# A change to a kernel

A Trainium2 kernel in raw Bass. Each change is traced through the code before it is run; then its result is given, and at the end why.

## The inputs

From the reference program:

~~~python
D_MODEL = 1024
BATCH = 1
SEQ = 1024
DEPTH = 1
DEC_BATCH = 1
DEC_SEQ = 512
PAST_LEN = 128
HEAD_DIM = 64
NA_HEADS = 8
WG_HEADS = 8
WG_KV_HEADS = 2
WG_GROUP = WG_HEADS // WG_KV_HEADS
NA_WIDTH = NA_HEADS * HEAD_DIM
WG_WIDTH = WG_HEADS * HEAD_DIM
WG_KV_WIDTH = WG_KV_HEADS * HEAD_DIM
MIX_WIDTH = NA_WIDTH + WG_WIDTH
IN_WIDTH = 3 * NA_WIDTH + WG_WIDTH + 2 * WG_KV_WIDTH
D_FF = -(-8 * D_MODEL // (3 * 256)) * 256
GRID_W = 64
NA_WIN_ROWS = 8
NA_WIN_COLS = 16
N_META = 16
WINDOW = 128
BLOCK = 128
T5_BUCKETS = 32
T5_MAX_DIST = 128
EPS = 1e-6
NEG_INF = -1e30
SPLITS = (NA_WIDTH, 2 * NA_WIDTH, 3 * NA_WIDTH, 3 * NA_WIDTH + WG_WIDTH,
          3 * NA_WIDTH + WG_WIDTH + WG_KV_WIDTH)
kernel_name = "hybrid_na_swa_encoder"
_drawn_inputs = setup_inputs
def setup_inputs(seed: int = 0) -> dict:
    key = jax.random.key(seed)
    ks = jax.random.split(key, 20)
    f32 = jnp.float32
    def nrm(k, shape, scale):
        return jax.random.normal(k, shape, f32) * scale
    def gain(k, shape):
        return 1.0 + 0.02 * jax.random.normal(k, shape, f32)
    return {
        "x_prompt": nrm(ks[0], (BATCH, SEQ, D_MODEL), 1.0),
        "x_sample": nrm(ks[1], (DEC_BATCH, DEC_SEQ, D_MODEL), 1.0),
        "meta_tokens": nrm(ks[2], (N_META, D_MODEL), 1.0),
        "t5_table": nrm(ks[3], (T5_BUCKETS, WG_HEADS), 0.1),
        "norm1_g": gain(ks[4], (DEPTH, D_MODEL)),
        "w_in": nrm(ks[5], (DEPTH, D_MODEL, IN_WIDTH), D_MODEL ** -0.5),
        "qn_a_g": gain(ks[6], (DEPTH, HEAD_DIM)),
        "kn_a_g": gain(ks[7], (DEPTH, HEAD_DIM)),
        "rpb_a": nrm(ks[8], (DEPTH, NA_HEADS, 2 * NA_WIN_ROWS - 1, 2 * NA_WIN_COLS - 1), 0.1),
        "qn_b_g": gain(ks[9], (DEPTH, HEAD_DIM)),
        "kn_b_g": gain(ks[10], (DEPTH, HEAD_DIM)),
        "sink_b": nrm(ks[11], (DEPTH, WG_HEADS), 0.5),
        "outn_a_g": gain(ks[12], (DEPTH, NA_WIDTH)),
        "outn_b_g": gain(ks[13], (DEPTH, WG_WIDTH)),
        "w_out": nrm(ks[14], (DEPTH, MIX_WIDTH, D_MODEL), MIX_WIDTH ** -0.5),
        "norm2_g": gain(ks[15], (DEPTH, D_MODEL)),
        "w_gate": nrm(ks[16], (DEPTH, D_MODEL, D_FF), D_MODEL ** -0.5),
        "w_up": nrm(ks[17], (DEPTH, D_MODEL, D_FF), D_MODEL ** -0.5),
        "w_down": nrm(ks[18], (DEPTH, D_FF, D_MODEL), D_FF ** -0.5),
    }
def setup_inputs(seed=0):
    import zlib
    import numpy as np
    out = dict(_drawn_inputs(seed))
    spreads = {}
    factors = {'qn_a_g': 4.822,
     'kn_a_g': 5.285,
     'qn_b_g': 4.968,
     'kn_b_g': 4.933,
     'sink_b': 8.0,
     'outn_a_g': 15.765,
     'outn_b_g': 15.586,
     'norm2_g': 5.117,
     't5_table': 3.443,
     'rpb_a': 3.094}
    for name, (base, spread) in spreads.items():
        noise = np.random.default_rng([zlib.crc32(name.encode()), seed]).standard_normal(out[name].shape)
        drawn = base * np.exp(spread * noise) if base else spread * noise
        out[name] = __import__('jax').numpy.asarray(drawn.astype(out[name].dtype))
    for name, factor in factors.items():
        out[name] = (out[name] * factor).astype(out[name].dtype)
    return out
~~~

## The kernel

This version passes the check below. Parts that the changes do not touch are left out, as marked.

~~~python
from contextlib import ExitStack
import numpy as np
import concourse.bass as bass
from concourse import mybir
F32 = mybir.dt.float32
F32R = mybir.dt.float32r
ALU = mybir.AluOpType
ACT = mybir.ActivationFunctionType
P = 128
D = 1024
KT = D // P
SEG = 512
NSEG = 3
NA = 8
HD = 64
META = 16
# ... lines 17 to 46 left out
def hybrid_encoder_layer(nc, x_prompt, x_sample, meta_tokens, t5_table, norm1_g, w_in, qn_a_g, kn_a_g,
# ... lines 48 to 53 left out
    def at(name, shape, dtype, offset):
        size = 4
        for s in shape[1:]:
            size *= s
        assert offset % 32 == 0 and BASE + offset + size <= END, (name, offset, size)
        return nc.alloc_sbuf_tensor_at(name, list(shape), dtype, offset=BASE + offset)
    class Region:
        def __init__(self, offset):
            self.offset = offset
        def __call__(self, name, shape, dtype=F32):
            t = at(name, shape, dtype, self.offset)
# ... lines 65 to 70 left out
    ident = r("ident", [P, P])
# ... lines 72 to 83 left out
    qm = r("qm", [P, NSEG, KT, SEG])
    qm_at = [small + g * KT * SEG * 4 for g in range(NSEG)]
    spare = at("spare", [P, SLOTS, 2 * SEG], F32, r.offset)
# ... lines 87 to 113 left out
    raw = [s(f"raw{i}", [P, SEG + META]) for i in range(2)]
# ... lines 115 to 133 left out
    sq_kv = at("sq_kv", [P, SEG], F32, s.offset)
# ... lines 135 to 145 left out
    rt_kv = at("rt_kv", [P, SEG], F32, s.offset)
    rinv_q = s("rinv_q", [P, 2 * SEG])
    assert BASE + s.offset <= END
    s = Region(qm_at[2] + KT * SEG * 4)
    woh, wol = s("woh", [P, KT, D], F32R), s("wol", [P, KT, D], F32R)
    msh = [s(f"msh{i}", [P, KT, P], F32R) for i in range(2)]
    msl = [s(f"msl{i}", [P, KT, P], F32R) for i in range(2)]
    assert v_at + 3 * 10240 <= s.offset and s.offset + 2 * D * 4 <= v_at + 4 * 10240
    wo_early = [at(f"wo_early{k}", [P, D], F32, (early_at if k < 2 else s.offset) + k % 2 * D * 4)
                for k in range(4)]
# ... lines 156 to 161 stand in the diff
    y_at -= y_at % 32
    assert s.offset <= y_at
    y = at("y", [P, 12, D], F32, y_at)
    raw_at = y_at - KT * 2 * P * 4
    assert s.offset <= raw_at
    graw = at("graw", [P, KT, 2 * P], F32, raw_at)
    s = Region(qm_at[2] + KT * SEG * 4)
    mvh, mvl = s("mvh", [P, 7, 4, 2 * P], F32R), s("mvl", [P, 7, 4, 2 * P], F32R)
    sth, stl = s("sth", [P, 7, 4, P], F32R), s("stl", [P, 7, 4, P], F32R)
    draw0, dh0, dl0 = s("draw0", [P, D]), s("dh0", [P, D], F32R), s("dl0", [P, D], F32R)
    dl1_at = s.offset
    dl1 = s("dl1", [P, D], F32R)
    sum4 = s("sum4", [P, 4, P])
    assert s.offset <= raw_at
    s = Region(y_at + 4 * D * 4)
    uraw = s("uraw", [P, KT, 2 * P])
    t_at = s.offset
    act_f = s("act_f", [P, 2, SEG])
    acth, actl = s("acth", [P, 2, SEG], F32R), s("actl", [P, 2, SEG], F32R)
    e1, u2, u5 = (s(n, [P, 2 * P]) for n in ("e1", "u2", "u5"))
# ... lines 182 to 188 stand in the diff
    table_a = nc.dram_tensor("table_a", [2, 3, NA, P, WIN], F32, kind="Internal").ap()
    table_b = nc.dram_tensor("table_b", [3, NA, P, KEYS], F32, kind="Internal").ap()
    y_dram = nc.dram_tensor("y_dram", [8, P, D], F32, kind="Internal").ap()
    rt_dram = nc.dram_tensor("rt_dram", [16, 16, P], F32, kind="Internal").ap()
    ht_dram = nc.dram_tensor("ht_dram", [P, KT, SEG], F32, kind="Internal").ap()
    with ExitStack() as ctx:
        bank = [ctx.enter_context(nc.psum_tensor(f"bank{i}", [P, 512], F32)) for i in range(8)]
        def sem(name):
            return ctx.enter_context(nc.semaphore(name))
# ... lines 198 to 289 left out
        mix_add = sem("mix_add")
# ... lines 291 to 293 left out
        turned2_out = sem("turned2_out")
# ... lines 295 to 297 left out
        turned2 = sem("turned2")
# ... lines 299 to 306 left out
        act_lo = sem("act_lo")
        y_add = sem("y_add")
        y_spilled = [sem(f"y_spilled{i}") for i in range(4)]
        y_again = [sem(f"y_again{t}") for t in range(4)]
        stored = [sem(f"stored{t}") for t in range(4)]
        s_done = sem("s_done")
# ... lines 313 to 319 left out
        prod = sem("prod")
# ... lines 321 to 323 left out
        def wait(eng, s, v):
            if not isinstance(v, int) or v > 0:
                eng.wait_ge(s, v)
        def waits_apart(eng, *waits):
            for s, v in waits:
                wait(eng, s, v)
# ... lines 330 to 341 left out
        for i, name in enumerate(order):
# ... lines 343 to 365 left out
        def turn_banks(g):
            return (bank[6], bank[7]) if g == 0 else (bank[2], bank[3])
# ... lines 368 to 381 left out
        def units(g, kind, slot):
            if g == 0 and kind != "q":
                return [(0, SEG // 2, bank[slot], bank[4 + slot]),
                        (SEG // 2, SEG // 2 + META, bank[2 + slot], bank[5])]
            return [(0, SEG, bank[slot], bank[4 + slot])]
# ... lines 387 to 392 left out
        def v_turns(g, kind):
            v = raw[1]
            if kind == "kvb" or g == 2:
                return [(v[:, t * P:(t + 1) * P], P, bank[6], t * P) for t in range(4)]
            return [(v[:, t * 64:(t + 1) * 64], 64, bank[6 + t // 4], (t % 4) * P) for t in range(8)]
        def v_dests(g, kind, i):
            c = 8 if kind == "kvb" else i * 2
            out = []
            if kind == "kvb":
                t0 = 0 if g == 2 else 4 * g
                parts = [(bank[6], 0, P, t0)]
            elif g == 2:
                parts = [(bank[6], 0, P, 0)]
            else:
                parts = [(bank[6 + j], 64 * g, 64, 4 * j) for j in range(2)]
# ... lines 408 to 439 left out
        class Head:
# ... lines 441 to 461 left out
            def q_parts(self):
                out = []
                for j, g in enumerate(SEGS[self.seq]):
# ... lines 465 to 496 left out
            def o_bank(self, half):
                return bank[self.o_banks + half]
            def o_parts(self, half, part):
# ... lines 500 to 504 left out
                for j, g in enumerate(SEGS[self.seq]):
# ... lines 506 to 511 left out
            def scale_parts(self):
                out = []
                for j, g in enumerate(SEGS[self.seq]):
# ... lines 515 to 548 left out
        PASS = NF // 2
        LAST = NSEG * PASS
        def cycles(eng, body):
            for g in range(NSEG):
# ... lines 553 to 557 left out
        X, Y, Z, W = (bank[i][:, 0:2 * P] for i in (0, 1, 2, 3))
        SLOT_BANK = (X, Y, Z, X, W, Z, W)
        SLOT_FRESH = (0, 1, 2, 4, 5)
        A21_OR_S2, S1 = (bank[i][:, :].rearrange("p (k c) -> p k c", c=P) for i in (7, 6))
        S_NEEDED = {1: 4, 2: 3, 4: 2, 5: 4}
        ST_POOL = (0, 3, 4, 5, 6)
        T_NEEDED = {1: 4, 2: 4, 4: 6, 6: 8}
        def quarters(raw):
            return {(i, j): raw[:, 4 * j:4 * j + 4, P * i:P * i + P] for i in range(2) for j in range(2)}
        def standing(raw, i):
            a = quarters(raw)
# ... lines 569 to 571 left out
        def moving(g, i):
            t1, t2, t3, t4 = (t[:, :, :] for t in tsum[g])
# ... lines 574 to 577 left out
        DOWN_BANK = (bank[4], bank[5])
        def down_tiles(g, q):
            if q == PASS - 1 and g == NSEG - 1:
# ... lines 581 to 584 left out
        def _(sp):
# ... lines 586 to 614 left out
            def lay_out_a0(c):
                R, W = GEO["prompt"]
# ... lines 617 to 646 left out
            with nc.allow_non_contiguous_dma("bias rows of 31 and per-head gains"):
                sp.dma_start(ident[:, :], c_ident).then_inc(ident_in, 16)
# ... lines 649 to 651 left out
                for j, g_ in enumerate((qn_a_g, kn_a_g, qn_b_g, kn_b_g)):
# ... lines 653 to 657 left out
                for j, g_ in enumerate((outn_a_g, outn_b_g)):
# ... lines 659 to 673 left out
                for q, seq in enumerate(("prompt", "sample")):
                    R, W = GEO[seq]
# ... lines 676 to 700 left out
            def bias_load(h):
                H = Head(h)
                head = H.p * 2 + H.hh
                if H.group == "A":
                    if h % 16 == 0:
                        sp.wait_ge(table_a_out[h // 16], 16 * H.cols)
                    else:
                        wait(sp, bias_ready, max(H.rows_free, h // 16 * 16))
# ... lines 709 to 735 left out
            def lay_out_a1(c):
                R, W = GEO["sample"]
# ... lines 738 to 789 left out
            def ffn_load(raw, cols, s_in, c):
                sp.dma_start(raw[:, :, :], cols[:, :, bass.ds(c * 2 * P, 2 * P)]).then_inc(s_in, 16)
# ... lines 792 to 804 left out
            def ffn_cycle(c, g, q):
                last = q == PASS - 1 and g == NSEG - 1
                column = 0 if q == PASS - 1 else c - PASS * g + 1
                if not last:
                    sp.wait_ge(st_lo_pool, c * 10 + 5)
                    ffn_load(graw, gate_cols, gate_in, column)
# ... lines 811 to 816 left out
                if not last:
                    sp.wait_ge(st_lo_pool, c * 10 + 10)
                    ffn_load(uraw, up_cols, up_in, column)
                if q == 0 and g == 0:
                    sp.wait_ge(turned2, 24)
                    for i in (2, 3):
                        sp.wait_ge(y_spilled[i], 32)
# ... lines 824 to 836 left out
            ffn_load(graw, gate_cols, gate_in, 0)
            for t in range(4, 12):
                sp.wait_ge(mix_add, 2 * t + 2)
                sp.dma_start(y_dram[t - 4], y[:, t, :]).then_inc(y_spilled[(t - 4) // 2], 16)
                if t == 7:
                    sp.wait_ge(y_spilled[0], 32)
                    sp.wait_ge(xn2_done, 6)
                    ffn_load(uraw, up_cols, up_in, 0)
            cycles(sp, ffn_cycle)
            store_y(NSEG - 1)
            for t in range(4):
                sp.wait_ge(stored[t], 16 * NSEG)
        @blk.gpsimd
        def _(pool):
# ... lines 851 to 897 left out
            def meta_values(h):
                H = Head(h)
                wait(pool, o_done, H.bd_free // GROUP)
                for j, src in enumerate((vmh, vml)):
# ... lines 902 to 916 left out
            def keep_meta(g):
                pool.wait_ge(expd, GROUP * g + GROUP)
                wait(pool, m_turned, g - 1)
# ... lines 920 to 922 left out
            def attention(seq):
# ... lines 924 to 933 left out
                for h in range(first, end):
# ... lines 935 to 946 left out
                    if first < h < end - ahead:
                        pool.wait_ge(bias_ready, h + ahead + 1)
                        wait(pool, meta_kept, H.first // GROUP + 1 if H.nt > GROUP else 0)
# ... lines 950 to 978 left out
            def standing_low(n, raw, i):
                pool.wait_ge(st_hi, n * 7 + i + 1)
                pool.tensor_tensor(stl[:, i, :, :], standing(raw, i), f32(sth[:, i, :, :]), ALU.subtract
                                   ).then_inc(st_lo_pool, 1)
# ... lines 983 to 985 left out
                    pool.tensor_tensor(dl[j][:, :], draw[j][:, :], f32(dh[j][:, :]), ALU.subtract).then_inc(down_lo, 1)
            def ffn_cycle(c, g, q):
                if q != 0 or g:
                    down_low(c - 1)
                for i in ST_POOL:
                    standing_low(c * 2 + 1, uraw, i)
                if q != PASS - 1 or g != NSEG - 1:
                    for i in ST_POOL:
# ... lines 994 to 1000 stand in the diff
        @blk.scalar
        def _(act):
            def norm_root(m, rows, x):
                wait(act, ss_done, m)
                act.activation(junk1[0:rows], x, ACT.Square, accum_out=ssq[0:rows, m:m + 1]).then_inc(ss_done, 1)
                act.wait_ge(ss_done, m + 1)
                act.activation(rms[0:rows, m:m + 1], ssq[0:rows, m:m + 1], ACT.Sqrt, bias=eps[0:rows, :],
                               scale=1.0 / D).then_inc(rms_done, 1)
            def norm():
                tiles = norm_tiles()
                def evac(m, rows, c0):
                    for b in range(2):
                        act.wait_ge(turned, 2 * m + b + 1)
                        src = bank[2 * (m % 2) + b][:, 0:4 * rows].rearrange("p (k c) -> p k c", c=rows)
# ... lines 1015 to 1040 left out
            def take_out(g, H):
# ... lines 1042 to 1049 left out
                elif g:
                    act.wait_ge(*((normed, 13 * g) if slot == 0 else (v_turned, 5 * g)))
                if is_normed(H):
                    sq = squares(g, kind)[0]
                    for u0, w, b, _ in us:
                        act.activation(raw[slot][:, u0:u0 + w], b[:, 0:w], ACT.Copy)
# ... lines 1056 to 1060 left out
                for j, (_, _, b, _) in enumerate(us):
                    src, dst = b[:, 0:n], raw[1][:, j * n:(j + 1) * n]
                    if kind == "kv":
                        W, rows = (16 if g == 2 else 8), n // GRID
                        src = src.rearrange("p (r t c) -> p t r c", r=rows, c=W)
                        dst = raw[1][:, 0:SEG].rearrange("p (t r c) -> p t r c", r=8, c=W)
# ... lines 1067 to 1074 left out
            def root(g, H):
# ... lines 1076 to 1078 left out
                if kind == "q":
                    if H >= 2:
                        act.wait_ge(normed, normed_of(g, H - 2))
                    elif g:
                        wait(act, k_lo, 5 * g)
                else:
                    wait(act, k_lo, value_of(g, H) - 1)
# ... lines 1086 to 1089 left out
            def value_high(g, H):
# ... lines 1091 to 1094 left out
                if g == 0:
                    op = act.activation(vmh[:, (value_of(g, H) - 1) * P:value_of(g, H) * P], bank[5][:, 0:P],
# ... lines 1097 to 1123 left out
            def project(g):
                for H in range(18):
# ... lines 1126 to 1134 left out
                    elif g == 1:
# ... lines 1136 to 1146 left out
                    elif H >= 2 and half_step(H - 2)[0] != "q" and slot == 0:
                        key_high(g, H - 2)
                    elif g == 1 and H == 0:
# ... lines 1150 to 1166 left out
            def raise_p(n):
# ... lines 1168 to 1170 left out
                wait(act, pv_done, n // 2 - RING + 1)
                act.activation(turned_to(pth, n), bank[2 + n % 2][:, 0:k * P].rearrange("p (k c) -> p k c", c=P),
                               ACT.Copy).then_inc(p_hi, 1)
            def raise_meta(g):
                act.wait_ge(m_turned, g + 1)
                act.wait_ge(p_turned, min(GROUP * g + 6, 128 if g < 32 else 192))
                wait(act, o_done, g - 1)
                act.activation(pmhl[0:64, g % 2, :], bank[3][0:64, WIN:WIN + P], ACT.Copy).then_inc(m_hi, 1)
# ... lines 1179 to 1194 left out
            def attention(seq):
# ... lines 1196 to 1198 left out
                for n in range(n0, n1 + 8):
# ... lines 1200 to 1207 left out
                    if pair is not None:
# ... lines 1209 to 1211 left out
                        wait(act, rt_stored, 16 * pair)
                        act.activation(rt_sb[0:rows, :], bank[2][0:rows, WIN:WIN + P], ACT.Copy
# ... lines 1214 to 1249 left out
            def group_root(i, slot, first=False):
                act.wait_ge(o_ss, i * 2 + slot + 1)
                if not first:
                    act.wait_ge(mix_add, (i - 1) * 4 + slot * 2 + 2)
                act.activation(group_rms[slot][:, :], bank[6][:, 0:2], ACT.Sqrt, bias=eps[:, :], scale=2.0 / D
# ... lines 1255 to 1258 left out
            def mix_ss(i, slot, first=False):
                tile_ = i * 2 + slot
                act.wait_ge(mix_add, i * 4 + slot * 2 + 2)
                if not first:
                    act.wait_ge(y_root, tile_)
                act.activation(junk2[:, :], y[:, bass.ds(tile_, 1), :].rearrange("p o c -> p (o c)"), ACT.Square,
                               accum_out=ssq[:, bass.ds(tile_, 1)]).then_inc(y_ss, 1)
                act.wait_ge(y_ss, tile_ + 1)
                act.activation(rms[:, bass.ds(tile_, 1)], ssq[:, bass.ds(tile_, 1)], ACT.Sqrt, bias=eps[:, :],
                               scale=1.0 / D).then_inc(y_root, 1)
            def mix_out(i, slot):
                for b in range(2):
                    act.wait_ge(turned2, i * 4 + slot * 2 + b + 1)
                    act.activation(mix_tile(i, slot)[:, 4 * b:4 * b + 4, :],
                                   bank[4 + b][:, :].rearrange("p (k c) -> p k c", c=P), ACT.Copy
                                   ).then_inc(turned2_out, 1)
# ... lines 1275 to 1283 left out
            for slot in range(2):
                mix_split(1, slot)
                mix_group(1, slot)
                mix_ss(0, slot, slot == 0)
            act.wait_ge(o_scaled, 16)
            with act.Fori(2, 5) as i:
                for slot in range(2):
                    mix_split(i, slot)
                    mix_group(i, slot)
                    mix_ss(i - 1, slot)
                    mix_out(i - 2, slot)
            for slot in range(2):
                mix_split(5, slot)
                if slot == 0:
                    mix_group(5, 0)
                else:
                    group_square(5, 1)
# ... lines 1301 to 1309 stand in the diff
                if i in T_NEEDED:
                    act.wait_ge(t_done, 8 * g + T_NEEDED[i])
                wait(act, prod, 14 * PASS * g + i - 6)
                act.activation(mvh[:, i, :, :], moving(g, i), ACT.Copy).then_inc(mv_hi, 1)
            def block21(n, raw, s_in, c):
                act.wait_ge(s_in, (c + 1) * 16)
                wait(act, st_lo_dve, n * 2)
                act.activation(A21_OR_S2, quarters(raw)[1, 0], ACT.Copy).then_inc(a21_out, 1)
            def down_high(c):
                act.wait_ge(down_in, (c + 1) * 32)
                wait(act, down_mm, c * 8)
                for j in range(2):
                    act.activation(dh[j][:, :], draw[j][:, :], ACT.Copy).then_inc(down_hi, 1)
            def first_product(n):
                act.wait_ge(prod, n * 7 + 1)
                wait(act, comb, n * 5 - 4)
                act.activation(e1[:, :], X, ACT.Copy).then_inc(e_done, 1)
            def silu(at_, src, s, v):
                act.wait_ge(s, v)
                act.activation(hidden(*at_), src, ACT.Silu).then_inc(silu_done, 1)
            def act_high(c):
                wait(act, down_mm, c * 8)
                for j in range(2):
                    act.wait_ge(m_done, c * 4 + 3 + j)
                    act.activation(acth[:, j, :], act_f[:, j, :], ACT.Copy).then_inc(act_hi, 1)
            def ffn_cycle(c, g, q):
# ... lines 1336 to 1342 stand in the diff
                    if q == PASS - 1 and not last:
                        moving_high(g + 1, i)
                if q != 0 or g:
                    block21(up_n, uraw, up_in, c)
# ... lines 1347 to 1356 stand in the diff
                    silu(at_, hidden(*at_), comb, gate_n * 5 + 3 + i)
                if last:
                    down_high(c)
                else:
                    block21(c * 2 + 2, graw, gate_in, c + 1)
# ... lines 1362 to 1385 stand in the diff
        @blk.vector
        def _(dve):
            dve.memset(eps[:, :], EPS).then_inc(eps_ready, 1)
            dve.memset(ones[:, :], 1.0)
            dve.memset(kmeta[:, :, META:MK].bitcast(F32), 0.0)
            def line_sums():
                dve.wait_ge(const_in, 16 * 13)
                for j in (0, 2):
                    dve.tensor_scalar(gains[:, j:j + 1], gains[:, j:j + 1], SCALE, None, ALU.mult)
                for k, c0 in enumerate(range(0, LEN_T5, 512)):
                    n = min(512, LEN_T5 - c0)
                    dve.wait_ge(line_mm, k + 1)
                    op = dve.tensor_tensor(line_b[:, c0:c0 + n], bank[5 + k][0:NA, 0:n], band[:, c0:c0 + n], ALU.add)
# ... lines 1399 to 1405 left out
            def norm():
                tiles = norm_tiles()
                def evac(m, rows, c0):
                    for b in range(2):
                        dve.wait_ge(turned_hi, 2 * m + b + 1)
                        src = bank[2 * (m % 2) + b][:, 0:4 * rows].rearrange("p (k c) -> p k c", c=rows)
# ... lines 1412 to 1421 left out
            def first_queries(seq):
                first = HEADS_OF[seq][0]
                for i, q in enumerate(qs[seq]):
# ... lines 1425 to 1430 left out
            def divide(g, H):
                kind, i, slot = half_step(H)
                raw_, rt = raw[slot], squares(g, kind)[1][slot]
# ... lines 1434 to 1448 left out
            def value_low(g, H):
# ... lines 1450 to 1454 left out
                if g == 0:
                    op = dve.tensor_tensor(vml[:, (v - 1) * P:v * P], bank[5][:, 0:P],
# ... lines 1457 to 1473 left out
            def project(g):
                for H in range(18):
# ... lines 1476 to 1481 left out
                    elif g == 1:
# ... lines 1483 to 1488 left out
                    elif H >= 2 and half_step(H - 2)[0] != "q" and H % 2 == 0:
                        key_low(g, H - 2)
                    elif g == 1 and H == 0:
# ... lines 1492 to 1502 left out
            def last_keys(g, k):
# ... lines 1504 to 1512 left out
                op = dve.scalar_tensor_tensor(out=rt_kv[:, c], in0=raw[0][:, c], scalar=gains[:, 3:4],
# ... lines 1514 to 1522 left out
            def highest(n):
# ... lines 1524 to 1528 left out
                if n % GROUP == 0:
                    wait(dve, p_turned, n - GROUP)
                    wait(dve, meta_kept, n // GROUP - 1)
                dve.wait_ge(scored, n + 1)
                dve.tensor_tensor_reduce(logit[:, n % (2 * GROUP), 0:w], bank[n % 2][:, 0:w], H.bias_of(t),
                                         -1.0, 3e38, ALU.add, ALU.min, negm[:, h % 2, t:t + 1]).then_inc(maxed, 1)
            def lower_p(n):
# ... lines 1536 to 1538 left out
                dve.tensor_tensor(turned_to(ptl, n), bank[2 + n % 2][:, 0:k * P].rearrange("p (k c) -> p k c", c=P),
                                  f32(turned_to(pth, n)), ALU.subtract).then_inc(p_lo, 1)
            def keep_meta(g):
                dve.wait_ge(expd, GROUP * g + GROUP)
                wait(dve, m_turned, g - 1)
# ... lines 1544 to 1546 left out
            def lower_meta(g):
# ... lines 1548 to 1550 left out
                dve.tensor_tensor(pm[64:P, :], bank[3][0:64, WIN:WIN + P], f32(pm[0:64, :]), ALU.subtract
# ... lines 1552 to 1558 left out
            def attention(seq):
# ... lines 1560 to 1570 left out
                for n in range(n0, n1 + 9):
# ... lines 1572 to 1586 left out
                    if n0 <= n - 2 < n1:
                        lower_p(n - 2)
                        h, t = where(n - 2)
                        if t == Head(h).nt - 1:
                            dve.wait_ge(expd, n - 1)
                            wait(dve, rt_turned, h // 2)
# ... lines 1593 to 1604 left out
                        sample_low(k)
            norm()
            for g in (0, 1):
                project(g)
            attention("prompt")
            project(2)
            attention("sample")
            for k in range(KT):
# ... lines 1613 to 1627 stand in the diff
                dve.wait_ge(o_sq, i * 2 + slot + 1)
                dve.tensor_reduce(osum[slot][:, :, :], osq[:, :, :].rearrange("p (g k) c -> p g c k", g=2),
                                  mybir.AxisListType.X, ALU.add).then_inc(o_sum, 1)
            def group_inverses(i, slot):
                dve.wait_ge(o_root, i * 2 + slot + 1)
                dve.reciprocal(group_rms[slot][:, :], group_rms[slot][:, :]).then_inc(o_inv, 1)
                dve.wait_ge(o_inv, i * 2 + slot + 1)
            def mix_adds(i, slot, half):
# ... lines 1636 to 1638 left out
                for group in range(2):
                    if group:
                        dve.wait_ge(mix_part, i * 4 + slot * 2 + half + 1)
                    op = dve.scalar_tensor_tensor(
                        out=yt, in0=bank[2 * half + group][:, :],
                        scalar=group_rms[slot][:, group:group + 1], in1=yt, op0=ALU.mult, op1=ALU.add)
                    op.then_inc(mix_add if group else mix_part, 1)
            def mixed(i, before):
                for slot in range(2):
# ... lines 1648 to 1651 left out
                        dve.wait_ge(g2_in, 16)
                    for half in range(2):
                        mix_adds(i, slot, half)
                    if before is not None:
                        normed2(before, slot, isinstance(before, int))
            mixed(0, None)
            mixed(1, 0)
            for part in (1, 2):
# ... lines 1660 to 1675 stand in the diff
                                  ).then_inc(st_lo_dve, 1)
            def token_sum(g, n):
                i, piece = n // 2, slice(n % 2 * 2, n % 2 * 2 + 2)
                t = [t_[:, piece, :] for t_ in tsum[g]]
                if i in (1, 3):
                    dve.wait_ge(t_done, 8 * g + n - 1)
                a = quarter(g, *((0, 1), (1, 1), (1, 1), (1, 0))[i])[:, piece, :]
                b = (quarter(g, 0, 0)[:, piece, :], t[0], quarter(g, 0, 1)[:, piece, :], t[1])[i]
                dve.tensor_tensor(t[i], a, b, ALU.subtract).then_inc(t_done, 1)
            def moving_low(g, i):
                dve.wait_ge(mv_hi, 7 * g + i + 1)
                dve.tensor_tensor(mvl[:, i, :, :], moving(g, i), f32(mvh[:, i, :, :]), ALU.subtract
                                  ).then_inc(mv_lo, 1)
            def first_sums(n):
                dve.wait_ge(prod, n * 7 + 2)
                dve.wait_ge(e_done, n + 1)
                dve.tensor_tensor(u2[:, :], Y, e1[:, :], ALU.add).then_inc(comb, 1)
                dve.wait_ge(prod, n * 7 + 3)
                dve.wait_ge(comb, n * 5 + 1)
                dve.tensor_tensor(u5[:, :], Z, u2[:, :], ALU.add).then_inc(comb, 1)
            def last_sum(n, i, dst):
                dve.wait_ge(prod, n * 7 + 5 + i)
                dve.wait_ge(comb, n * 5 + 2)
                dve.tensor_tensor(dst, (W, Z, W)[i], (u5, u5, u2)[i][:, :], ALU.add).then_inc(comb, 1)
            def times(c, n, i):
                if i < 0:
                    dve.wait_ge(prod, n * 7 + 4)
# ... lines 1703 to 1706 left out
                dve.tensor_tensor(a_, X if i < 0 else (Y, Z, W)[i], a_, ALU.mult).then_inc(m_done, 1)
            def act_low(c, j):
                dve.wait_ge(act_hi, c * 2 + j + 1)
                dve.tensor_tensor(actl[:, j, :], act_f[:, j, :], f32(acth[:, j, :]), ALU.subtract).then_inc(act_lo, 1)
# ... lines 1711 to 1716 left out
                    dve.tensor_tensor(yt, DOWN_BANK[half][:, :], yt, ALU.add).then_inc(y_add, 1)
                    if then is not None:
                        then(2 * t + half)
            def ffn_cycle(c, g, q):
                first = q == 0 and g == 0
                last = q == PASS - 1 and g == NSEG - 1
                gate_n, up_n = c * 2, c * 2 + 1
                turn = q == PASS - 1 and not last
# ... lines 1725 to 1751 stand in the diff
                if not last:
                    weight_sums(c * 2 + 2, graw)
                first_sums(up_n)
                if not last:
                    standing_low(c * 2 + 2, graw, 1)
# ... lines 1757 to 1803 stand in the diff
                act_low(LAST - 1, j)
            for t in range(4):
                add_down(LAST - 1, NSEG - 1, None, t)
        @blk.tensor
        def _(pe):
            pe.wait_ge(ident_in, 16)
            def line_products():
                pe.wait_ge(const_in, 16 * 13)
                pe.wait_ge(t5_in, 16 * 3)
                for k, c0 in enumerate(range(0, LEN_T5, 512)):
                    n = min(512, LEN_T5 - c0)
                    pe.matmul(bank[5 + k][0:NA, 0:n], t5_sb[:, :], bucket[:, c0:c0 + n], start=True, stop=True
                              ).then_inc(line_mm, 1)
            def norm():
                for m, rows, _, _ in norm_tiles():
                    pe.wait_ge(xn_done, m + 1)
                    for b in range(2):
                        wait(pe, turned_lo, 2 * (m - 2) + b + 1)
                        for k in range(4):
                            c = (4 * b + k) * P
                            op = pe.transpose(bank[2 * (m % 2) + b][:, k * rows:(k + 1) * rows],
                                              xt[m % 3][0:rows, c:c + P], ident[0:rows, 0:rows])
# ... lines 1826 to 1828 left out
            def x_turn(n):
                g = n // 4
                pe.wait_ge(xn_done, 5 + n + 1)
                for b in range(2):
                    wait(pe, staged, 2 * n - 1 + b if n % 4 else 0)
                    for k in range(4):
                        op = pe.transpose(turn_banks(g)[b][:, k * P:(k + 1) * P],
                                          xs[n % 2][:, b, k * P:(k + 1) * P], ident[:, :])
# ... lines 1837 to 1861 left out
            def after(g, H):
                kind, i, slot = half_step(H)
                v = v_number(g, kind, i)
                if is_normed(H):
# ... lines 1866 to 1869 left out
                    wait(pe, root_done, j - 1 if kind == "q" and H else j)
                    if H == 0:
                        wait(pe, v_lo, 5 * g)
                    if g == 0 and kind != "q":
                        wait(pe, v_lo, v)
# ... lines 1875 to 1881 left out
                wait(pe, v_lo, v)
                if g == 0 and H == 9:
                    pe.wait_ge(staged, 8)
                for src, rows, b, c0 in v_turns(g, kind):
                    op = pe.transpose(b[0:rows, c0:c0 + P], src, ident[:, :])
                if g == 0:
                    pe.wait_ge(root_done, normed_number(g, kind, 0, i) + 1)
                    op = pe.transpose(bank[5][:, 0:P], vtm[:, :], ident[:, :])
                op.then_inc(v_turned, 1)
            def project(g):
                for H in range(18):
# ... lines 1893 to 1895 left out
                    elif g == 1:
# ... lines 1897 to 1901 left out
            def scores(n):
# ... lines 1903 to 1912 left out
                wait(pe, maxed, n - 1)
                S = bank[n % 2]
# ... lines 1915 to 1920 left out
            def turn(n, c):
                return pe.transpose(bank[2 + n % 2][:, c * P:(c + 1) * P],
                                    logit[:, n % (2 * GROUP), MK + c * P:MK + (c + 1) * P], ident[:, :])
            def turn_meta(g):
                pe.wait_ge(meta_kept, g + 1)
                pe.transpose(bank[3][0:64, WIN:WIN + P], pmeta[:, g % 2, :], ident[:, :]).then_inc(m_turned, 1)
            def turn_sums(pair):
                nt = Head(2 * pair).nt
                pe.wait_ge(inv_done, 2 * pair + 2)
                pe.transpose(bank[2][0:2 * nt, WIN:WIN + P], rinv[:, 0:2 * nt], ident[:, :]).then_inc(rt_turned, 1)
# ... lines 1931 to 1951 left out
            def attention(seq):
                n0, n1 = TILES[seq]
                pe.wait_ge(q_zero, 1 if seq == "prompt" else 2)
                for n in range(n0 - 1, n1 + 5):
# ... lines 1956 to 1964 left out
                    if summed:
# ... lines 1966 to 1971 left out
                        if fresh:
                            wait(pe, o_out, max(2 * duo // GROUP - 3, n0 // GROUP))
                    pair = pair_beside(m, seq)
                    beside = m % GROUP == 1 and n0 <= m - 5 < n1
                    for i in range(3):
                        if summed and i < 2:
                            op = values(duo, t + side, i, fresh and i == 0)
                        if i == 0 and (chunks or beside or pair is not None):
                            wait(pe, p_lo, min(m - 1, n1))
# ... lines 1981 to 1986 left out
                        if i < chunks:
                            turned = turn(m, i)
# ... lines 1989 to 2005 left out
            def mix(i, first, before, last=False):
                for slot in range(2):
                    if before is not None:
                        turn2(before, slot, isinstance(before, int) and before == 0 and slot == 0)
# ... lines 2010 to 2012 left out
                    for half in range(2):
                        c = slice(half * 512, half * 512 + 512)
                        if not (first and slot == 0):
                            pe.wait_ge(mix_add, i * 4 + slot * 2 + half - 1)
                        for k in range(KT):
                            if first and slot == 0 and half == 0:
                                pe.wait_ge(wo_lo, k + 1)
                            op = product(pe, bank[2 * half + k // 4][:, :],
# ... lines 2021 to 2023 left out
                        if half == 0:
                            pe.wait_ge(o_sum, i * 2 + slot + 1)
                            if not (first and slot == 0):
                                pe.wait_ge(o_root, i * 2 + slot)
                            for group in range(2):
                                op = pe.matmul(bank[6][:, group:group + 1], osum[slot][:, group, :],
                                               ones[:, 0:1], start=(group == 0), stop=True,
                                               skip_group_check=True)
# ... lines 2032 to 2045 stand in the diff
            mix(2, False, 0)
            with pe.Fori(3, 5) as i:
                mix(i, False, i - 2)
            mix(5, False, 3, True)
# ... lines 2050 to 2059 stand in the diff
                        pe.wait_ge(st_lo_pool, n * 5 + ST_POOL.index(i) + 1)
                    else:
                        pe.wait_ge(st_lo_dve, n * 2 + i)
                    if i in (0, 1, 2, 4) and gate:
                        wait(pe, m_done, c * 4 - 4 + (1, 2, 3, 0, 4)[i])
                    elif i == 0:
                        pe.wait_ge(silu_done, c * 4 + 1)
                    elif i in (1, 2, 4):
                        pe.wait_ge(comb, n * 5 - 5 + (0, 1, 4, 0, 5)[i])
                    elif i == 3:
# ... lines 2070 to 2075 left out
                    op.then_inc(prod, 1)
            def down(c, tiles, first=False):
                pe.wait_ge(down_lo, c * 2 + 2)
                pe.wait_ge(act_lo, c * 2 + 2)
# ... lines 2080 to 2087 left out
                                         (dh[j][:, col], dl[j][:, col]), j == 0, j == 1)
                        op.then_inc(down_mm, 1)
            def ffn_cycle(c, g, q):
                first = q == 0 and g == 0
                seven_products(c * 2, c, g, q, True)
                tiles = down_tiles(g, q)
                start = g == 0 and q == 1
                if not first and len(tiles[0]):
# ... lines 2096 to 2102 stand in the diff
            cycles(pe, ffn_cycle)
            down(LAST - 1, range(4))
def shape_constants():
    ident = np.eye(P, dtype=np.float32)
    head = np.arange(P) // HD
    head_mean = (head[:, None] == head[None, :]).astype(np.float32) / np.float32(HD)
    row, tile_ = np.arange(P)[:, None], np.arange(GROUP)[None, :]
    block = np.concatenate([row % 64 // META == tile_, row // META == tile_], 1).astype(np.float32)
    mask = np.full((2, P, 3, WIN), MASKED, np.float32)
    for q, seq in enumerate(("prompt", "sample")):
        R, W = GEO[seq]
# ... lines 2114 to 2134 left out
    return {"c_ident": ident, "c_head_mean": head_mean, "c_block": block, "c_mask_a": mask,
# ... lines 2136 to 2139 left out
def kernel(**inputs):
# ... lines 2141 to 2150 left out
    for i, shape in enumerate(_OUTS):
# ... lines 2152 to 2155 left out
~~~

## The check

Each version is built for the chip and then run in the instruction-level simulator with its race detector on. The run must end, and the outputs must be finite and agree with the reference within bounds. A version can fail by a data race, a semaphore race, a deadlock, NaN or inf, wrong values, a read of memory that it has not written, or a refusal by the build. The simulator fills memory that was never written with NaN and refuses most reads of bytes that still belong to an earlier tile.

## Change 1, to the kernel above

~~~diff
--- before.py
+++ after.py
@@ -156,6 +156,7 @@
     xn = [s(f"xn{i}", [P, D]) for i in range(2)]
     g2 = s("g2", [P, D])
     junk2 = s("junk2", [P, D])
+    last_xn = [xn[1], junk2]
     osq = s("osq", [P, KT, P])
     osum = [s(f"osum{i}", [P, 2, P]) for i in range(2)]
     y_at = END - BASE - 12 * D * 4
@@ -182,7 +183,7 @@
     draw = [draw0, s("draw1", [P, D])]
     dh, dl = [dh0, s("dh1", [P, D], F32R)], [dl0, dl1]
     assert BASE + s.offset <= END
-    tsum = [[at(f"tsum0{i}", [P, 4, 2 * P], F32, a) for i, a in enumerate((dl1_at, t_at, t_at + 4096, t_at + 8192))]]
+    tsum = [[at(f"tsum0{i}", [P, 4, 2 * P], F32, a) for i, a in enumerate((t_at, t_at + 4096, dl1_at, t_at + 8192))]]
     tsum += [[at(f"tsum1{i}", [P, 4, 2 * P], F32, qm_at[0] + i * 4096) for i in range(4)]] * 2
     line_a_dram = nc.dram_tensor("line_a_dram", [6, NA, LEN_A], F32, kind="Internal").ap()
     line_b_dram = nc.dram_tensor("line_b_dram", [3, NA, LEN_B], F32, kind="Internal").ap()
@@ -994,7 +995,7 @@
                         standing_low(c * 2 + 2, graw, i)
             for i in ST_POOL:
                 if i == 5:
-                    pool.wait_ge(turned2, 22)
+                    pool.wait_ge(turned2, 18)
                 standing_low(0, graw, i)
             cycles(pool, ffn_cycle)
             down_low(LAST - 1)
@@ -1301,9 +1302,9 @@
                 mix_ss(4, slot)
                 mix_out(3, slot)
             group_root(5, 1)
-            def standing_high(n, raw, i):
+            def standing_high(n, raw, i, after_banks=False):
                 if i in S_NEEDED:
-                    act.wait_ge(s_done, n * 4 + S_NEEDED[i])
+                    act.wait_ge(s_done, n * 4 + (3 if after_banks else S_NEEDED[i]))
                 wait(act, prod, n * 7 + i - 6)
                 act.activation(sth[:, i, :, :], standing(raw, i), ACT.Copy).then_inc(st_hi, 1)
             def moving_high(g, i):
@@ -1336,7 +1337,7 @@
                 gate_n, up_n = c * 2, c * 2 + 1
                 last = q == PASS - 1 and g == NSEG - 1
                 def up_high(i):
-                    standing_high(up_n, uraw, i)
+                    standing_high(up_n, uraw, i, q == 0 and g == 0 and i == 1)
                 def gate_high(i):
                     if not last:
                         standing_high(c * 2 + 2, graw, i)
@@ -1347,10 +1348,16 @@
                     act_high(c - 1)
                     down_high(c - 1)
                     first_product(gate_n)
-                for i in range(3):
-                    up_high(i)
-                wait(act, act_lo, c * 2)
-                silu((0, 0), X, prod, gate_n * 7 + 4)
+                if q == 0 and g == 0:
+                    up_high(0)
+                    silu((0, 0), X, prod, gate_n * 7 + 4)
+                    up_high(1)
+                    up_high(2)
+                else:
+                    for i in range(3):
+                        up_high(i)
+                    wait(act, act_lo, c * 2)
+                    silu((0, 0), X, prod, gate_n * 7 + 4)
                 for i in range(3, 7):
                     up_high(i)
                 for i, at_ in enumerate(ORDER):
@@ -1362,24 +1369,27 @@
                 first_product(up_n)
                 for i in range(7):
                     gate_high(i)
-                if q == 0 and g == 0:
-                    mix_out(5, 1)
+                    if q == 0 and g == 0 and i >= 5:
+                        mix_out(5, i - 5)
             block21(0, graw, gate_in, 0)
             mix_ss(5, 0)
             mix_out(4, 0)
             act.wait_ge(mix_mm, 24)
             for i in range(7):
+                if i == 0:
+                    standing_high(0, graw, 0)
+                    moving_high(0, 0)
+                    mix_out(4, 1)
+                    continue
                 moving_high(0, i)
                 standing_high(0, graw, i)
-                if i == 0:
-                    mix_out(4, 1)
-                elif i == 2:
+                if i == 2:
                     act.wait_ge(y_spilled[2], 32)
                     first_product(0)
                 elif i == 3:
                     block21(1, uraw, up_in, 0)
-            mix_ss(5, 1)
-            mix_out(5, 0)
+                elif i == 4:
+                    mix_ss(5, 1)
             act.activation(ssq[:, 0:1], eps[:, :], ACT.Silu)
             cycles(act, ffn_cycle)
             act_high(LAST - 1)
@@ -1613,15 +1623,17 @@
                 dve.wait_ge(wo_hi, k + 1)
                 dve.scalar_tensor_tensor(out=wol[:, k, :], in0=wo_raw(k), scalar=out_gain[:, k:k + 1],
                                          in1=f32(woh[:, k, :]), op0=ALU.mult, op1=ALU.subtract).then_inc(wo_lo, 1)
-            def normed2(i, slot, first):
+            def normed2(i, slot, first, last=False):
                 tile_ = i * 2 + slot
                 dve.wait_ge(y_root, tile_ + 1)
                 r_ = rms[:, bass.ds(tile_, 1)]
                 dve.reciprocal(r_, r_).then_inc(y_inv, 1)
                 dve.wait_ge(y_inv, tile_ + 1)
-                if not first:
+                if last:
+                    dve.wait_ge(turned2, 20)
+                elif not first:
                     dve.wait_ge(turned2, tile_ * 2 - 2)
-                dve.scalar_tensor_tensor(out=xn[slot][:, :],
+                dve.scalar_tensor_tensor(out=(last_xn if last else xn)[slot][:, :],
                                          in0=y[:, bass.ds(tile_, 1), :].rearrange("p o c -> p (o c)"),
                                          scalar=r_, in1=g2[:, :], op0=ALU.mult, op1=ALU.mult).then_inc(xn2_done, 1)
             def group_sums(i, slot):
@@ -1660,16 +1672,21 @@
                 dve.wait_ge(y_in[part], 16)
             with dve.Fori(2, 5) as i:
                 mixed(i, i - 1)
-            def weight_sums(n, raw):
+            def bank_sums(n, raw):
                 a = quarters(raw)
                 dve.wait_ge(a21_out, n + 1)
                 dve.tensor_tensor(S1, A21_OR_S2, a[1, 1], ALU.add).then_inc(s_done, 1)
                 dve.tensor_tensor(a[1, 0], a[0, 0], A21_OR_S2, ALU.subtract).then_inc(s_done, 1)
                 dve.wait_ge(s_done, n * 4 + 2)
                 dve.tensor_tensor(A21_OR_S2, S1, a[0, 0], ALU.subtract).then_inc(s_done, 1)
+            def fourth_sum(n, raw):
+                a = quarters(raw)
                 wait(dve, st_lo_pool, n * 5)
                 dve.wait_ge(s_done, n * 4 + 3)
                 dve.tensor_tensor(sum4[:, :, :], a[0, 1], A21_OR_S2, ALU.subtract).then_inc(s_done, 1)
+            def weight_sums(n, raw):
+                bank_sums(n, raw)
+                fourth_sum(n, raw)
             def standing_low(n, raw, i):
                 dve.wait_ge(st_hi, n * 7 + i + 1)
                 dve.tensor_tensor(stl[:, i, :, :], standing(raw, i), f32(sth[:, i, :, :]), ALU.subtract
@@ -1725,27 +1742,27 @@
                 def tokens_low(i):
                     if turn:
                         moving_low(g + 1, i)
-                if q == 0 and g == 1:
-                    dve.wait_ge(turned2_out, 24)
+                if q == 1 and g < 2:
+                    dve.wait_ge(turned2_out, 16 + 8 * g)
                 def tokens_sum(n):
-                    if q in (0, 1) and g < NSEG - 1 and n < 4:
-                        token_sum(g + 1, 4 * q + n)
+                    if q == 1 and g < NSEG - 1:
+                        token_sum(g + 1, n)
                 tiles = down_tiles(g, q)
                 if not first:
                     act_low(c - 1, 0)
                     act_low(c - 1, 1)
-                weight_sums(up_n, uraw)
                 if not first:
+                    weight_sums(up_n, uraw)
                     first_sums(gate_n)
                 standing_low(up_n, uraw, 1)
-                standing_low(up_n, uraw, 2)
+                if not first:
+                    standing_low(up_n, uraw, 2)
                 for i in range(3):
                     last_sum(gate_n, i, hidden(*ORDER[i]))
+                    if first and i == 1:
+                        standing_low(up_n, uraw, 2)
                 if first:
-                    normed2(5, 1, False)
-                    dve.wait_ge(turned2_out, 16)
-                    for n in range(4):
-                        tokens_sum(n)
+                    fourth_sum(up_n, uraw)
                 else:
                     for t in tiles[0]:
                         add_down(c - 1, g, q, t, tokens_sum)
@@ -1757,47 +1774,51 @@
                 tokens_low(0)
                 if not last:
                     standing_low(c * 2 + 2, graw, 2)
+                if first:
+                    for slot in range(2):
+                        normed2(5, slot, False, True)
                 times(c, up_n, -1)
                 for i in range(3):
                     last_sum(up_n, i, (Y, Z, W)[i])
                     times(c, up_n, i)
-                    if i < 2:
-                        tokens_low(1 + i)
-                tokens_low(3)
+                    if i == 0:
+                        tokens_low(1)
                 if not first:
                     for t in tiles[1]:
                         add_down(c - 1, g, q, t, tokens_sum)
-                        if t < 3:
-                            tokens_low(4 + t)
+                        tokens_low(2 + t)
+                    if turn:
+                        tokens_low(6)
             group_sums(5, 0)
             group_inverses(5, 0)
+            dve.wait_ge(turned2_out, 8)
+            dve.wait_ge(y_spilled[1], 32)
+            for n in range(4):
+                token_sum(0, n)
             for half in range(2):
                 mix_adds(5, 0, half)
             normed2(4, 0, False)
             group_sums(5, 1)
             normed2(4, 1, False)
-            dve.wait_ge(turned2_out, 8)
-            dve.wait_ge(y_spilled[1], 32)
-            for n in range(4):
-                token_sum(0, n)
+            token_sum(0, 4)
+            token_sum(0, 5)
             group_inverses(5, 1)
             mix_adds(5, 1, 0)
             weight_sums(0, graw)
-            normed2(5, 0, False)
-            token_sum(0, 4)
-            token_sum(0, 5)
+            moving_low(0, 0)
             mix_adds(5, 1, 1)
-            moving_low(0, 0)
             standing_low(0, graw, 1)
             moving_low(0, 1)
             standing_low(0, graw, 2)
             moving_low(0, 2)
+            moving_low(0, 3)
             dve.wait_ge(y_spilled[2], 32)
             token_sum(0, 6)
             token_sum(0, 7)
-            moving_low(0, 3)
             first_sums(0)
-            for i in range(4, 7):
+            moving_low(0, 4)
+            bank_sums(1, uraw)
+            for i in range(5, 7):
                 moving_low(0, i)
             cycles(dve, ffn_cycle)
             for j in range(2):
@@ -2032,14 +2053,14 @@
                             op.then_inc(o_ss, 1)
                             if last and slot == 1:
                                 turn2(4, 0)
-            def turn2(i, slot, first=False):
+            def turn2(i, slot, first=False, last=False):
                 pe.wait_ge(xn2_done, i * 2 + slot + 1)
                 for b in range(2):
                     if not first:
                         pe.wait_ge(turned2_out, i * 4 + slot * 2 + b - 1)
                     for k in range(4):
                         c = (4 * b + k) * P
-                        op = pe.transpose(bank[4 + b][:, k * P:(k + 1) * P], xn[slot][:, c:c + P], ident[:, :])
+                        op = pe.transpose(bank[4 + b][:, k * P:(k + 1) * P], (last_xn if last else xn)[slot][:, c:c + P], ident[:, :])
                     op.then_inc(turned2, 1)
             mix(0, True, None)
             mix(1, False, None)
@@ -2050,10 +2071,10 @@
             turn2(4, 1)
             def seven_products(n, c, g, q, gate):
                 for i in range(7):
-                    if i == 0 and gate and q == 0 and g == 0:
-                        pe.wait_ge(mix_add, 24)
-                    if i == 2 and gate and q == 0 and g == 0:
-                        turn2(5, 0)
+                    if i in (0, 2) and gate and q == 0 and g == 0:
+                        pe.wait_ge(mix_add, 23 + i // 2)
+                    if i == 6 and not gate and q == 0 and g == 0:
+                        turn2(5, 0, last=True)
                     if gate and q == 0:
                         pe.wait_ge(mv_lo, 7 * g + i + 1)
                     if i in ST_POOL:
@@ -2096,7 +2117,7 @@
                     down(c - 1, tiles[0], start)
                 seven_products(c * 2 + 1, c, g, q, False)
                 if first:
-                    turn2(5, 1)
+                    turn2(5, 1, last=True)
                     pe.wait_ge(turned2_out, 24)
                 elif len(tiles[1]):
                     down(c - 1, tiles[1], start and not len(tiles[0]))
~~~

### Trace

1. Hunks in order.
 - `last_xn = [xn[1], junk2]`: homes for tiles 10 and 11.
 - `tsum[0]`: t1, t2, t3 move to `t_at`, `t_at+4096`, `dl1_at`; t4 stays at `t_at+8192`.
 - Pool: wait on `turned2` 22 becomes 18.
 - `standing_high`: `after_banks` lowers the `s_done` wait from 4 to 3 for uraw, i=1, first cycle.
 - Act cycle 0: silu earlier; `mix_out(5, ·)` after `gate_high(5)` and `(6)`; prologue reordered, `mix_ss(5,1)` at i=4.
 - `normed2`: `last` waits `turned2` 20.
 - `weight_sums` split into `bank_sums` and `fourth_sum`.
 - DVE cycle: token sums only at q=1; `turned2_out` waits 16+8g; new `tokens_low` order. DVE prologue reordered.
 - PE: `mix_add` 23/24 before products 0/2; `turn2(5,0)` before up product 6.

2. Overlays, in bytes from the region start. First layout: woh 0, wol 32768, msh 65536, msl 73728, xn0 81920, xn1 86016, g2 90112, junk2 94208, osq 98304, osum 102400. Second: mvh 0, mvl 28672, sth 57344, stl 71680, draw0 86016, dh0 90112, dl0 94208, dl1 98304, sum4 102400. A stl slot is 2048 bytes, so xn0 is stl[5] and stl[6], xn1 is draw0, junk2 is dl0, osq is dl1. `t_at` is y_at+24576: t1, t2, t4 lie on y tiles 6, 7, 8.

3. Is Pool's 18 enough for stl[5]? xn0's last tenant is now tile 8, whose two increments bring `turned2` to 18. Tiles 10 and 11 no longer touch xn0. It is enough.

4. Are xn1 and junk2 free for tiles 10 and 11? Tile 9 leaves xn1 at `turned2` 20, which `dve.wait_ge(turned2, 20)` requires. Act last writes junk2 in `mix_ss(5,1)`; tile 11 waits `y_root` 12, raised after it. Later, draw0 is loaded after `sp.wait_ge(turned2, 24)`; dl0 and dh0 follow `down_in`, hence that wait too. Both lifetimes close.

5. Token buffers. Sums 0 to 3 write tiles 6 and 7 after `y_spilled[1]` 32; act's reads of those tiles precede `y_root` 7 and 8, which `normed2(3, ·)` waited on. The spill needs `mix_add` 16, already reached. `turned2_out` 8 covers tiles 0 to 3. t3 replaces osq after `group_sums(5,1)`, the reader, with `normed2(4,1)`'s wait on `y_inv` between them. t4 waits `y_spilled[2]`. SP's waits before its graw load are partly left out; the printed spill waits (`mix_add`, `y_spilled[0]`, `xn2_done` 6) are satisfied earlier.

6. Does the early silu overwrite t1? `silu((0,0))` writes `act_f`, now t1. It waits prod 4; PE product 3 waits `mv_lo` 4, so `moving_low` 0 to 3 are complete. `T_NEEDED` {1:4, 2:4, 4:6, 6:8} and the sums `u2 = Y + e1`, `u5 = Z + u2` place t2 at i=1 and t1 at i=2. Products 4 and 6 use t3 and t4, outside act_f. dl1 is written only after `down_high(0)`, behind act's `m_done` waits in `act_high(0)`, which follow DVE's `moving_low(0,4)`. No overlap in time.

7. Bank 7 and `after_banks`. ScalarE and VectorE on one bank and quadrant at once, even both reading, raise a collision, as the Trainium skill's PSUM page states. Act's `up_high(1)` reads S2 from bank 7 at `s_done` 7. Could `fourth_sum(1)` read it then? DVE first runs `standing_low(1, uraw, 1)`, which waits `st_hi` 9, raised by that act read. The sum is therefore later.

8. Could act's `block21(2)` write bank 7 under `fourth_sum(1)`? Its own wait, `st_lo_dve` 4, no longer implies the fourth sum. Act's queue, however, has `up_high(5)` before it, which waits `s_done` 8, the fourth sum itself. ScalarE's queue is strict FIFO per the skill. Bank 6: `up_high(2)` waits `s_done` 7, after the last operation of `bank_sums(1)`. `bank_sums(1)` follows DVE's `standing_low(0, ·, 2)`, itself after act's read. sum4 reuse waits `st_lo_pool` 5. These all hold.

9. PE banks. `mix_adds` half 0 uses banks 0 and 1, half 1 banks 2 and 3. Tile 11 half 0 is `mix_add` 23, half 1 is 24. Products 0 and 1 write X and Y (banks 0, 1) after 23; product 2 writes Z (bank 2) after 24. The split matches the banks.

10. Prologue progress. DVE's `moving_low(0,0)` needs act's i=0 work, which follows `mix_mm` 24. Act then waits at `mix_out(4,1)` for `normed2(4,1)`, earlier on DVE. `weight_sums(0)` gives act i=1 its `s_done` 4. Product 0 gets `mix_add` 23 and `mv_lo` 1, so `first_product(0)` proceeds. `mix_adds(5,1,1)` comes before anything DVE needs from i=3; `block21(1)` needs `st_lo_dve` 2, already issued; `bank_sums(1)` follows. `mix_ss(5,1)` waits `mix_add` 24, already raised. No cycle.

11. Cycle 0 progress. PE stops before up product 6 (prod 13) for `xn2_done` 11. DVE reaches `normed2(5,0)` after `weight_sums(2)`, `first_sums(1)` (prod 10) and `standing_low(2, ·, 2)` (`st_hi` 17, prod 10). None needs prod 14. PE then needs `turned2_out` 19 and 20, from tile 9. Act's `gate_high(5)` needs prod 13, then `mix_out(5,0)` takes 21 and 22; `gate_high(6)` needs prod 14, issued after `turn2(5,0)`. `turn2(5,1)` needs `turned2_out` 21 and 22, which do not wait on prod 14. `mix_out(5,1)` completes 24. The chain runs out.

12. Later cycles. At q=1, `then(2 * t + half)` over four tiles gives n = 0 to 7; `down_mm` counting 8 per cycle agrees. Waits 16 and 24 cover segments 1 and 2, and `t_done` reaches 8(g+1)+8 long before q=PASS-1. On the turn, `tokens_low` runs 0, 1, then 2+t, then 6. The body of `down_tiles` is left out; the removed `if t < 3` points to t running 0 to 3 in `tiles[1]`, giving 2 to 5. A middle cycle, q=5, makes no token work. Sequence and `mv_hi` values agree.

13. Weighing. No fault stands. The riskiest new access is the bank 7 read in `fourth_sum(1)` beside act, closed by `dve.wait_ge(st_hi, n * 7 + i + 1)` before it and by `up_high(5)`'s `s_done` 8 after it. Residual doubt lies in unseen SP waits and `down_tiles`. The forecast is a pass.

Verdict before the run: it passes the check (chance of passing: 82 in 100).

### Result

The version passed the check. It also gave the right result on a Trainium2 chip.

## Why change 1 passed

A near version deadlocked:

~~~text
DeadlockException: Deadlock detected!
simulate(): machine quiescent with 42 timeline(s) still parked — deadlock:
  core 0 I-15391: parked on SemWait { wait: SyncWait { sync_type: semaphore, id: 252, ant_name: Some("comb"), wait_mode: sem_ge_imm, wait_value: Some(3), wait_reg: None }, receive_overhead_ns: 29 }
  core 0 I-1817: parked on SemWait { wait: SyncWait { sync_type: semaphore, id: 244, ant_name: Some("st_hi"), wait_mode: sem_ge_imm, wait_value: Some(11), wait_reg: None }, receive_overhead_ns: 35 }
~~~

From that version to this one:

~~~diff
--- before.py
+++ after.py
@@ -1303,7 +1303,7 @@
                 mix_out(3, slot)
             group_root(5, 1)
-            def standing_high(n, raw, i):
+            def standing_high(n, raw, i, after_banks=False):
                 if i in S_NEEDED:
-                    act.wait_ge(s_done, n * 4 + S_NEEDED[i])
+                    act.wait_ge(s_done, n * 4 + (3 if after_banks else S_NEEDED[i]))
                 wait(act, prod, n * 7 + i - 6)
                 act.activation(sth[:, i, :, :], standing(raw, i), ACT.Copy).then_inc(st_hi, 1)
@@ -1338,5 +1338,5 @@
                 last = q == PASS - 1 and g == NSEG - 1
                 def up_high(i):
-                    standing_high(up_n, uraw, i)
+                    standing_high(up_n, uraw, i, q == 0 and g == 0 and i == 1)
                 def gate_high(i):
                     if not last:
~~~

The tightest place is S2 in bank 7 during the first cycle. DVE now runs `standing_low(up_n, uraw, 1)` before `fourth_sum(up_n, uraw)`. The former waits `st_hi` 7+1+1 = 9, which act raises in `up_high(1)`. So `up_high(1)` must not itself wait for the fourth sum.

`3 if after_banks else S_NEEDED[i]` makes its wait 4+3 = 7, the last increment of `bank_sums(1)` in the prologue. The same `st_hi` 9 keeps DVE's fourth-sum read of bank 7 behind act's read. The PSUM skill page calls two engines reading one bank and quadrant at once a collision, so this order is needed. Before the change, `weight_sums(up_n, uraw)` raised all four sums ahead of `standing_low`, so waiting for 4 was safe.

In the near version act waits `s_done` 8 while DVE waits `st_hi` 9: a cycle. The message fits. Its `st_hi` 11 is Pool's `standing_low` for i = 3 (7+3+1), behind the stopped act. `comb` 3 would come from the first `last_sum`, which stands behind DVE's stopped `standing_low`; whose wait it is cannot be told from the two entries printed. That the cycle decides the case follows from the code; the message does not print the `s_done` or `st_hi` 9 waits.

The trace in hindsight. The forecast was right. Step 7 decided it: `up_high(1)` at `s_done` 7, then DVE's wait on `st_hi` 9, then `fourth_sum(1)`. It used that order against a bank collision and did not spell out that the old value 8 would close a cycle. Step 7's claim that slot 1 reads S2, step 6's slots for t1 to t4, and step 12's range of t rest on the left-out bodies of `standing`, `moving` and `down_tiles`; step 12 says so. The pass settles for the simulator the doubts of step 13, the unseen SP waits and `down_tiles`; the chip also gave the right result.

To carry over. When a sum is moved later on one engine, check every wait on its counter by another engine whose own increment the first engine needs before it reaches that sum. If such a wait is lowered, check that the handshake still separates the two reads of the PSUM bank.
